# Two-layer network with attention and gated recurrence mixers and product-key expert layers

A Trainium2 kernel in raw Bass, and a series of changes to it. Each change is traced through the code, then its result is given.

The residual `X` stays in SBUF while each layer runs a token mixer and then `peer`, which goes through four token blocks of eight heads with sixteen experts per head. The Vector engine picks the experts, the Pool engine gathers their rows into the eight-row ring `gath`, and the Vector engine takes dot products with the first half of each row. The Scalar engine turns each dot product into a weight on the diagonal matrix `diag`, and the Tensor engine adds `diag` times the second half of the row into PSUM banks 0 and 1. Engines are ordered by semaphores wrapped in `Event`: `at(n)` is `n + prime + 1`, with `prime` 8 for `slot_done` and 2 for most others. Dependent instructions on one engine go through `link`, which raises a chain semaphore and waits for its count.

## The inputs

The reference program's inputs, by name, type and shape:

~~~text
x: float32 [1, 512, 1024]
norm_mix: float32 [2, 1024]
norm_ffn: float32 [2, 1024]
final_norm: float32 [1024]
even_w_in: float32 [1, 1024, 2328]
gmlp_ln_w: float32 [1, 512]
gmlp_w_s: float32 [1, 4, 128, 128]
gmlp_b_s: float32 [1, 4, 128]
nsa_cmp_pos: float32 [1, 32, 64]
nsa_ck_w1: float32 [1, 2048, 128]
nsa_ck_w2: float32 [1, 128, 64]
nsa_cv_w1: float32 [1, 2048, 128]
nsa_cv_w2: float32 [1, 128, 64]
even_w_out: float32 [1, 1024, 1024]
odd_w_in: float32 [1, 1024, 4096]
hgrn_lower_bounds: float32 [2, 1024]
hgrn_norm_w: float32 [1, 1024]
odd_w_out: float32 [1, 1024, 1024]
peer_w_q: float32 [2, 1024, 2048]
peer_keys: float32 [2, 8, 2, 128, 128]
peer_u: float32 [2, 16384, 1024]
peer_v: float32 [2, 16384, 1024]
~~~

## The kernel

This version passes the check below. Parts that the changes do not touch are left out, as marked.

~~~python
import concourse.bass as bass
from concourse import mybir
from contextlib import ExitStack
D_MODEL = 1024
SEQ = 512
DEPTH = 2
P = 128
TB = SEQ // P
KC = D_MODEL // P
EPS = 1e-6
NEG = -1e30
A_GROUPS = 4
B_HEADS = 8
HD = 64
CMP_BLOCK = 32
CMP_STRIDE = 16
N_CMP = (SEQ - CMP_BLOCK) // CMP_STRIDE + 1
W_EVEN = 2328
TM_UV = 1024
TM_ALL = 1304
C_HEADS = 8
LEVELS = 7
P_HEADS = 8
TOPK = 16
NKEYS = 128
ROW = 2 * D_MODEL
NBUF = 8
EARLY = 2
class Event:
    def __init__(self, sem, prime=2):
        self.sem, self.prime = sem, prime
    def at(self, n):
        return n + self.prime + 1
class Chain:
    def __init__(self, eng, sem):
        self.eng, self.sem, self.n = eng, sem, 0
    def __call__(self, ins):
        self.n += 1
        ins.then_inc(self.sem, 1)
        self.eng.wait_ge(self.sem, self.n)
    def reset(self):
        self.eng.sem_clear(self.sem)
        self.n = 0
def build(nc, x, wcol_mix, w_ffn, w_fin, w_even, ln_w, ws_t, b_s, pos, ck1, ck2, cv1, cv2, w_out_e,
# ... lines 45 to 48 left out
    ALU = mybir.AluOpType
    ACT = mybir.ActivationFunctionType
    AXX = mybir.AxisListType.X
    ds = bass.ds
    with ExitStack() as ctx:
        def sb(name, shape, dt=fp32):
            return ctx.enter_context(nc.sbuf_tensor(name, shape, dt))
        def sem(name):
            return ctx.enter_context(nc.semaphore(name))
        events = []
        def event(name, prime=2):
            e = Event(sem(name), prime)
            events.append(e)
            return e
        RA = sb("region_a", [P, KC * W_EVEN])
        RG = sb("region_g", [P, NBUF * ROW])
        RH = sb("region_h", [P, KC * SEQ])
        RC = sb("region_c", [P, 5632])
        X = sb("x_res", [P, TB + 1, D_MODEL])
# ... lines 68 to 78 left out
        PS = ctx.enter_context(nc.psum_tensor("ps", [P, 8, 512], fp32))
        def carve(region, at, *shape):
            n = 1
            for s in shape:
                n *= s
            v = region[:, at:at + n]
            if len(shape) == 2:
                v = v.rearrange("p (a b) -> p a b", a=shape[0])
            if len(shape) == 3:
                v = v.rearrange("p (a b c) -> p a b c", a=shape[0], b=shape[1])
            return v
        def taker(region, start=0):
            at = [start]
            def take(*shape):
                n = 1
                for s in shape:
                    n *= s
                v = carve(region, at[0], *shape)
                at[0] += n
                assert at[0] <= region.shape[1], (at[0], region.shape)
                return v
            return take
# ... lines 101 to 162 left out
        lbraw = sb("lbraw", [P, 2, 8])
        wq = carve(RA, 0, KC, 2 * D_MODEL)
        keysT = carve(RA, KC * 2 * D_MODEL, 2 * P_HEADS, NKEYS)
        gath = carve(RG, 0, NBUF, ROW)
        th = taker(RH)
        XN = th(D_MODEL)
        XN2 = th(D_MODEL)
        hTb = th(KC, P)
        wrow = th(D_MODEL)
        tp = taker(RC)
        diag = tp(NBUF, P)
        q_sb = tp(2, P)
        qT_sb = tp(2, P)
        s1 = tp(2, P)
        s2 = tp(2, P)
        cand = tp(2 * P)
        cand2 = tp(2 * P)
        oneh = tp(2, TOPK, TOPK)
        vtop = tp(2, TOPK)
        itop = tp(2, TOPK).bitcast(u32)
        itopf = tp(2, TOPK)
        best = tp(TOPK)
        bpos = tp(TOPK).bitcast(u32)
        bij = tp(2, TOPK).bitcast(u32)
        bijf = tp(2, TOPK)
        esel = tp(2, TOPK)
        experts = sb("experts", [P, 2 * TOPK], u32)
        gexp = tp(TOPK)
        gate = sb("gate", [P, 2, TOPK])
        gstat = sb("gstat", [P, 4])
        dots = tp(2 * TOPK)
        gact = tp(2 * TOPK)
        wts = tp(2 * TOPK)
        rsb = sb("rsb", [P, 1])
        wfin = level_mask[:].rearrange("p a b -> p (a b)").bitcast(fp32)
        primed = sem("primed")
        consts = sem("consts")
        pool_chain, dve_chain, act_chain = sem("pool_chain"), sem("dve_chain"), sem("act_chain")
        half_set = sem("half_set")
        x_in = [sem(f"x_in{tb}") for tb in range(TB)]
        fm_in, tm_in, wcol_in = sem("fm_in"), sem("tm_in"), sem("wcol_in")
        small_in, w1_in, wout_in = sem("small_in"), sem("w1_in"), sem("wout_in")
        dup_in = sem("dup_in")
        wq_in, ffn_in, lb_in = sem("wq_in"), sem("ffn_in"), sem("lb_in")
        slab_in = [sem("slab_in0"), sem("slab_in1")]
        fin_in, stored = sem("fin_in"), sem("stored")
        xss_ready, xrs_ready = event("xss_ready"), event("xrs_ready")
        ss_ready, rs_ready = event("ss_ready"), event("rs_ready")
        xn_ready, xT_done, hT_ready = event("xn_ready"), event("xT_done"), event("hT_ready")
        fm_done, fm_out = event("fm_done"), event("fm_out")
        tv_done, v_out = event("tv_done"), event("v_out")
        tm_done, uv_out, vsw_out = event("tm_done"), event("uv_out"), event("vsw_out")
        ln_ss, ln_rs, ln_done = event("ln_ss"), event("ln_rs"), event("ln_done")
        mix_done, a_ready, aT_done, aT_out = event("mix_done"), event("a_ready"), event("aT_done"), event("aT_out")
        posb_done, posb_out, hid_done, hid_out, cmp_done, cmp_out = (
            event(n) for n in ("posb_done", "posb_out", "hid_done", "hid_out", "cmp_done", "cmp_out"))
        q_staged, gate_sig = event("q_staged"), event("gate_sig")
        sc_done, z_ready, ec_ready, pc_ready, p_ready, pT_done, pT_out, pv_done, o_ready = (
            event(n) for n in ("sc_done", "z_ready", "ec_ready", "pc_ready", "p_ready", "pT_done", "pT_out",
                               "pv_done", "o_ready"))
        oT_done, oT_out = event("oT_done"), event("oT_out")
        cs_done, pcT_done, pcT_out = event("cs_done"), event("pcT_done"), event("pcT_out")
        wo_done, wo_out = event("wo_done"), event("wo_out")
        pr_done = event("pr_done")
        sig_ready, fg_ready, lf_ready, dd_ready, e_ready, qe_ready, ke_ready, lv_out = (
            event(n) for n in ("sig_ready", "fg_ready", "lf_ready", "dd_ready", "e_ready", "qe_ready",
                               "ke_ready", "lv_out"))
        lv_done = event("lv_done", 4)
        og_final = event("og_final")
        i_out, kds_ready, ebe_ready, kd_ready, kdT_done, kdT_out, kv_done, s_ready, oi_done, osq_ready = (
            event(n) for n in ("i_out", "kds_ready", "ebe_ready", "kd_ready", "kdT_done", "kdT_out", "kv_done",
                               "s_ready", "oi_done", "osq_ready"))
        oss_ready, ors_ready, og_ready, ogT_done, ogT_out = (
            event(n) for n in ("oss_ready", "ors_ready", "og_ready", "ogT_done", "ogT_out"))
        qk_ready, ig_free = event("qk_ready"), event("ig_free")
        pxn_ready, pxT_done, pxT_out = event("pxn_ready"), event("pxT_done"), event("pxT_out")
        rq_done, rq_out, rqT_done, rqT_out, rs_done, rs_out = (
            event(n) for n in ("rq_done", "rq_out", "rqT_done", "rqT_out", "rs_done", "rs_out"))
        routed, gexp_in, gexp_out = event("routed"), event("gexp_in"), event("gexp_out")
        dots_ready, diag_ready = event("dots_ready"), event("diag_ready")
        slot_done = event("slot_done", NBUF)
        acc_done, acc_out = event("acc_done"), event("acc_out")
        gathered = [sem(f"gathered{i}") for i in range(NBUF)]
        block = ctx.enter_context(nc.Block())
        def after(eng, ev, n):
            v = ev.at(n)
            if isinstance(v, int):
                eng.wait_ge(ev.sem, v)
            else:
                r = eng.to_reg(v)
                eng.wait_ge(primed, 1)
                eng.wait_ge(ev.sem, r)
        def reached(eng, s, v):
            if isinstance(v, int):
                eng.wait_ge(s, v)
            else:
                r = eng.to_reg(v)
                eng.wait_ge(primed, 1)
                eng.wait_ge(s, r)
        def bc(ap, n):
            shape = list(ap.shape)
            return ap.unsqueeze(len(shape)).broadcast_to(shape + [n])
        def bmid(ap, n):
            return ap.unsqueeze(1).broadcast_to([ap.shape[0], n, ap.shape[1]])
        def v3(ap, a):
            return ap.rearrange("p (a b) -> p a b", a=a)
        UNITS = 8
        def unit(i):
            return i // 2, i % 2
        OUT_BANKS = (0, 6, 0, 2)
        LAYER_SLOTS = TB * P_HEADS * TOPK
        LAYER_UNITS = TB * P_HEADS
# ... lines 275 to 327 left out
        def _(pool):
# ... lines 329 to 336 left out
            def inverse_root(src, dst, n, count):
                link(g.tensor_scalar(dst, src, 1.0 / count, EPS, ALU.mult, ALU.add))
                link(g.tensor_tensor(dst, dst, half[:, 0:n], ALU.pow))
# ... lines 340 to 378 left out
            def peer(layer):
# ... lines 380 to 383 left out
                def gathers(up):
                    for e in range(2):
                        after(pool, routed, up * 2 + (e + layer * (LAYER_UNITS + 1)))
                        for k in range(TOPK):
                            after(pool, slot_done, up * (2 * TOPK) + (e * TOPK + k - NBUF + layer * LAYER_SLOTS))
                            g.indirect_dma_start(
                                out=gath[:, k % NBUF, :], out_offset=None, in_=tab,
                                in_offset=bass.IndirectOffsetOnAxis(
                                    ap=experts[:, e * TOPK + k:e * TOPK + k + 1], axis=0),
                            ).then_inc(gathered[k % NBUF], 16)
                pool.wait_ge(wo_done.sem, wo_done.at(layer * TB + TB - 1))
                gathers(0)
# ... lines 396 to 425 left out
        def _(act):
# ... lines 427 to 430 left out
            for ch in range(8):
                act.wait_ge(fm_done.sem, fm_done.at(ch))
                dst = qT[:, ch, :] if ch < 4 else (kvc[:, ch - 4, :] if ch < 6 else kT[:, ch - 6, :])
                a.activation(dst, PS[:, 6 + ch % 2, :], ACT.Copy).then_inc(fm_out.sem, 1)
            def gmlp_out(tb):
                act.wait_ge(aT_done.sem, aT_done.at(tb))
                a.activation(mixT[:, 0:4, tb * P:(tb + 1) * P], v3(PS[:, 7, :], 4), ACT.Copy).then_inc(aT_out.sem, 1)
            for tb in range(TB):
                act.wait_ge(tv_done.sem, tv_done.at(tb))
                act.wait_ge(ln_done.sem, ln_done.at(tb - 1))
                a.activation(gv, PS[:, 3 * (tb % 2) + 1, :], ACT.Gelu_apprx_tanh).then_inc(v_out.sem, 1)
                if tb:
                    gmlp_out(tb - 1)
                act.wait_ge(tm_done.sem, tm_done.at(tb))
                act.wait_ge(a_ready.sem, a_ready.at(tb - 1))
                a.activation(gu, PS[:, 3 * (tb % 2), :], ACT.Gelu_apprx_tanh).then_inc(uv_out.sem, 1)
                a.activation(vsw[:, tb, :, :], PS[:, 3 * (tb % 2) + 2, 0:256].rearrange("p (a b) -> p a b", a=2),
                             ACT.Copy)
                a.activation(gates[:, tb, :], PS[:, 3 * (tb % 2) + 2, 256:280], ACT.Copy).then_inc(vsw_out.sem, 1)
                if tb == 0:
                    act.wait_ge(posb_done.sem, posb_done.at(0))
# ... lines 452 to 458 left out
                    a.activation(kcmp[:], PS[:, 3, 0:N_CMP], ACT.Copy)
                    a.activation(vcmp[:], PS[0:N_CMP, 4, 0:2 * HD], ACT.Copy).then_inc(cmp_out.sem, 1)
            act.wait_ge(vsw_out.sem, vsw_out.at(TB - 1))
            link(a.activation(gates.rearrange("p a b -> p (a b)"), gates.rearrange("p a b -> p (a b)"), ACT.Sigmoid))
            act.sem_inc(gate_sig.sem, 1)
            gmlp_out(TB - 1)
            with act.Fori(0, 4) as c:
# ... lines 466 to 469 left out
                a.activation(pc.rearrange("p a b c -> p (a b c)"), pc.rearrange("p a b c -> p (a b c)"), ACT.Exp,
                             scale=0.125).then_inc(ec_ready.sem, 1)
                def exps(i):
                    qb, e = unit(i)
                    par, nk = i % 2, (qb + 1) * P
                    after(act, z_ready, c * (UNITS + 1) + (i + 1))
                    after(act, pT_done, c * UNITS + (i - 2))
                    for br in range(2):
                        last = a.activation(ps_[:, par, br * SEQ:br * SEQ + nk], zs[:, par, br * SEQ:br * SEQ + nk],
                                            ACT.Exp, bias=nmax[:, par, br:br + 1], scale=0.125,
                                            accum_out=sums[:, par, br:br + 1])
                    last.then_inc(p_ready.sem, 1)
                exps(0)
                after(act, pcT_done, c)
                a.activation(pcT[:, :, :, :].rearrange("p a b c -> p a (b c)"),
                             PS[0:N_CMP, 6:8, :], ACT.Copy).then_inc(pcT_out.sem, 1)
                for i in range(UNITS):
                    qb, e = unit(i)
# ... lines 488 to 490 left out
                    a.activation(pTs[:, par, :].rearrange("p (a b) -> p a b", a=2)[:, :, 0:nk], PS[:, 4:6, 0:nk],
                                 ACT.Copy).then_inc(pT_out.sem, 1)
                    if i + 1 < UNITS:
                        exps(i + 1)
                after(act, oT_done, c)
                a.activation(mixT[:, ds(c + 4, 1), :].rearrange("p a b -> p (a b)"), PS[:, 4, :],
                             ACT.Copy).then_inc(oT_out.sem, 1)
            def peer(layer):
                U0, S0, B0 = layer * LAYER_UNITS, layer * LAYER_SLOTS, layer * (TB + 1)
                Q0, R0 = layer * (LAYER_UNITS + 2), layer * (LAYER_UNITS + 1)
                def soft(r):
                    after(act, gexp_in, r)
                    a.activation(gexp, best, ACT.Exp, bias=gstat[:, 0:1],
                                 accum_out=gstat[:, 1:2]).then_inc(gexp_out.sem, 1)
                def weigh(e, k, slot):
                    q = e * TOPK + k
                    after(act, dots_ready, slot)
                    link(a.activation(gact[:, q:q + 1], dots[:, q:q + 1], ACT.Gelu_apprx_tanh))
                    link(a.activation(wts[:, q:q + 1], gact[:, q:q + 1], ACT.Copy, scale=gate[:, e, k:k + 1]))
                    after(act, slot_done, slot - NBUF)
                    a.activation(diag[:, k % NBUF, :], ident, ACT.Copy,
                                 scale=wts[:, q:q + 1]).then_inc(diag_ready.sem, 1)
                def queries_out(r):
                    after(act, rq_done, r)
                    a.activation(q_sb, v3(PS[:, 4, 0:256], 2), ACT.Copy).then_inc(rq_out.sem, 1)
                def transposed_queries_out(r):
                    after(act, rqT_done, r)
                    a.activation(qT_sb, v3(PS[:, 5, 0:256], 2), ACT.Copy).then_inc(rqT_out.sem, 1)
                link.reset()
                act.wait_ge(pxT_done.sem, pxT_done.at(B0))
                for j in range(2):
                    i = a.activation(hTb[:, 4 * j:4 * j + 4, :], v3(PS[:, 2 + j, :], 4), ACT.Copy)
                i.then_inc(pxT_out.sem, 1)
                queries_out(Q0)
                transposed_queries_out(Q0)
                soft(R0)
                queries_out(Q0 + 1)
                transposed_queries_out(Q0 + 1)
                def pair(b, u, last):
                    for e in range(2):
                        after(act, routed, u + (e + R0))
                        for k in range(TOPK):
                            weigh(e, k, u * TOPK + (e * TOPK + k + S0))
                            if last and e == 0 and k == 0:
                                after(act, pxT_done, b + (B0 + 1))
                                after(act, rq_done, u + (Q0 + 1))
                                for j in range(2):
                                    i = a.activation(hTb[:, 4 * j:4 * j + 4, :], v3(PS[:, 2 + j, :], 4), ACT.Copy)
                                i.then_inc(pxT_out.sem, 1)
                            if k == 3:
                                soft(u + (e + 1 + R0))
                            if k == 6:
                                queries_out(u + (e + 2 + Q0))
                            if k == 8:
                                transposed_queries_out(u + (e + 2 + Q0))
                        link.reset()
                with act.Fori(0, TB) as b:
                    with act.Fori(0, P_HEADS // 2 - 1) as hp:
                        pair(b, b * P_HEADS + hp * 2, False)
                    pair(b, b * P_HEADS + (P_HEADS - 2), True)
            peer(0)
            link.reset()
            link(a.activation(lb[:, 0, :], lb[:, 1, :], ACT.Sigmoid))
            act.sem_inc(lf_ready.sem, 1)
            def sigmoids(h):
                after(act, pr_done, h)
                a.activation(sigm, PS[:, 1, :], ACT.Sigmoid)
                a.activation(dE[:, 0, :], PS[:, 0, :], ACT.Sigmoid).then_inc(sig_ready.sem, 1)
                gi = PS[:, 2:4, :].rearrange("p a (b c) -> p (a b) c", b=2)
                a.activation(v3(iS, 4), gi[:, :, 0:P], ACT.Copy)
                a.activation(v3(dE[:, 1, :], 4), gi[:, :, P:2 * P], ACT.Sigmoid).then_inc(i_out.sem, 1)
            def head_pair(hp, final):
                for e in range(2):
# ... lines 564 to 572 left out
                    after(act, kdT_done, h)
                    a.activation(kdT, PS[:, 6, :], ACT.Copy).then_inc(kdT_out.sem, 1)
                    after(act, oi_done, h)
                    a.activation(v3(eb, 4), v3(PS[:, 6, :], 4), ACT.Square).then_inc(osq_ready.sem, 1)
                    if not (final and e == 1):
                        sigmoids(h + 1)
                    after(act, ogT_done, h)
                    a.activation(mixT[:, ds(h, 1), :].rearrange("p a b -> p (a b)"), PS[:, 7, :],
                                 ACT.Copy).then_inc(ogT_out.sem, 1)
            sigmoids(0)
            with act.Fori(0, C_HEADS // 2 - 1) as hp:
# ... lines 584 to 587 left out
        def _(dve):
# ... lines 589 to 616 left out
            for tb in range(TB):
# ... lines 618 to 626 left out
                dve.wait_ge(ln_rs.sem, ln_rs.at(tb))
                v.tensor_tensor(v3(gvn, 4), v3(gvn, 4), bc(rstd[:, 4:8], P), ALU.mult).then_inc(ln_done.sem, 1)
                dve.wait_ge(mix_done.sem, mix_done.at(tb))
                dve.wait_ge(uv_out.sem, uv_out.at(tb))
                for gr in range(A_GROUPS):
                    last = v.scalar_tensor_tensor(gsq[:, gr * P:(gr + 1) * P], PS[:, 6, gr * P:(gr + 1) * P],
                                                  bs_sb[:, gr:gr + 1], gu[:, gr * P:(gr + 1) * P], ALU.add, ALU.mult)
                last.then_inc(a_ready.sem, 1)
                dve.wait_ge(aT_done.sem, aT_done.at(tb))
            link.reset()
# ... lines 637 to 693 left out
            def final_norm(b):
                v.scalar_tensor_tensor(X[:, b, :], X[:, b, :], final_rstd[:, b:b + 1], wfin, ALU.mult, ALU.mult
                                       ).then_inc(og_final.sem, 1)
            def residual(layer, tb, mark):
                dve.wait_ge(wo_done.sem, wo_done.at(layer * TB + tb))
                p = OUT_BANKS[tb]
                link(v.tensor_tensor(X[:, tb, :].rearrange("p (a b) -> p a b", a=2),
                                     X[:, tb, :].rearrange("p (a b) -> p a b", a=2), PS[:, p:p + 2, :], ALU.add))
                dve.sem_inc(wo_out.sem, 1)
                link(v.tensor_tensor_reduce(out=XN, in0=X[:, tb, :], in1=X[:, tb, :], scale=1.0,
                                            scalar=0.0, op0=ALU.mult, op1=ALU.add, accum_out=stat[:, tb:tb + 1]))
                if mark:
                    dve.sem_inc(ss_ready.sem, 1)
            def peer(layer):
# ... lines 708 to 712 left out
                def prologue(b):
                    link(v.tensor_copy(rsb[:], rstd[:, ds(b, 1)]))
                    link(v.scalar_tensor_tensor(XN2, X[:, ds(b, 1), :].rearrange("p a d -> p (a d)"), rsb[:], wrow,
                                                ALU.mult, ALU.mult))
                    dve.sem_inc(pxn_ready.sem, 1)
                def first8(vals, idx, src):
                    link(v.max(vals[:, 0:8], src))
                    link(v.max_index(idx[:, 0:8], vals[:, 0:8], src))
                def without8(vals, src, spare):
                    link(v.match_replace(spare, vals[:, 0:8], src, -3e38))
                def next8(vals, idx, spare):
                    link(v.max(vals[:, 8:16], spare))
                    link(v.max_index(idx[:, 8:16], vals[:, 8:16], spare))
                def scores_in(r):
                    after(dve, rs_done, r)
                    link(v.tensor_copy(s1, v3(PS[:, 6, 0:256], 2)))
                    dve.sem_inc(rs_out.sem, 1)
                    first8(vtop[:, 0, :], itop[:, 0, :], s1[:, 0, :])
                def scores_1():
                    without8(vtop[:, 0, :], s1[:, 0, :], s2[:, 0, :])
                    next8(vtop[:, 0, :], itop[:, 0, :], s2[:, 0, :])
                def scores_2():
                    first8(vtop[:, 1, :], itop[:, 1, :], s1[:, 1, :])
                    without8(vtop[:, 1, :], s1[:, 1, :], s2[:, 1, :])
                def scores_3():
                    next8(vtop[:, 1, :], itop[:, 1, :], s2[:, 1, :])
                    link(v.tensor_copy(itopf, itop))
                def sums_of_pairs():
                    link(v.tensor_tensor(v3(cand, TOPK), bc(vtop[:, 0, :], TOPK), bmid(vtop[:, 1, :], TOPK), ALU.add))
                    link(v.max(best[:, 0:8], cand))
                def best_1():
                    link(v.max_index(bpos[:, 0:8], best[:, 0:8], cand))
                    without8(best, cand, cand2)
                def best_2():
                    next8(best, bpos, cand2)
                    link(v.tensor_scalar(gstat[:, 0:1], best[:, 0:1], -1.0, None, ALU.mult))
                    dve.sem_inc(gexp_in.sem, 1)
                def places():
                    link(v.tensor_scalar(bij[:, 0, :], bpos, 4, None, ALU.logical_shift_right))
                    link(v.tensor_scalar(bij[:, 1, :], bpos, 15, None, ALU.bitwise_and))
                    link(v.tensor_copy(bijf, bij))
                def looked_up(p):
                    oh = oneh[:, p, :, :]
                    link(v.tensor_tensor(oh, bc(bijf[:, p, :], TOPK), bmid(iota16[:], TOPK), ALU.is_equal))
                    link(v.tensor_tensor(oh, oh, bmid(itopf[:, p, :], TOPK), ALU.mult))
                    link(v.tensor_reduce(esel[:, p, :], oh, AXX, ALU.add))
                def gates_of(e, r, slots):
                    link(v.scalar_tensor_tensor(experts[:, e * TOPK:(e + 1) * TOPK], esel[:, 0, :], float(NKEYS),
                                                esel[:, 1, :], ALU.mult, ALU.add))
                    after(dve, gexp_out, r)
                    link(v.reciprocal(gstat[:, 2:3], gstat[:, 1:2]))
                    after(dve, diag_ready, slots)
                    link(v.tensor_scalar(gate[:, e, :], gexp, gstat[:, 2:3], None, ALU.mult))
                    dve.sem_inc(routed.sem, 1)
                link(v.tensor_copy(rsb[:], rstd[:, 0:1]))
                link(v.scalar_tensor_tensor(XN2, X[:, 0, :], rsb[:], wrow, ALU.mult, ALU.mult))
                dve.sem_inc(pxn_ready.sem, 1)
                residual(layer, 1, False)
                scores_in(Q0)
                scores_1()
                scores_2()
                scores_3()
                sums_of_pairs()
                best_1()
                best_2()
                places()
                looked_up(0)
                looked_up(1)
                gates_of(0, R0, S0 - 1)
                residual(layer, 2, False)
                residual(layer, 3, True)
                scores_in(Q0 + 1)
                scores_1()
                scores_2()
                scores_3()
                link.reset()
                def dot_product(u, e, k):
                    buf = k % NBUF
                    rounds = TOPK // NBUF
                    reached(dve, gathered[buf], u * (16 * rounds) + 16 * (rounds * (U0 + e) + k // NBUF + 1))
                    q = e * TOPK + k
                    v.tensor_tensor_reduce(out=gath[:, buf, 0:D_MODEL], in0=gath[:, buf, 0:D_MODEL], in1=XN,
                                           scale=1.0, scalar=0.0, op0=ALU.mult, op1=ALU.add,
                                           accum_out=dots[:, q:q + 1]).then_inc(dots_ready.sem, 1)
                def pair(b, u, first, last):
                    for e in range(2):
                        for k in range(TOPK):
                            if not (first and e == 0 and k < EARLY):
                                dot_product(u, e, k)
                            if last and e == 0 and k == 0:
                                dve.wait_ge(rs_ready.sem, rs_ready.at(1 + 3 * layer))
                                prologue(b + 1)
                            if k == 0:
                                sums_of_pairs()
                            if k == 1:
                                best_1()
                            if k == 2:
                                best_2()
                            if k == 3:
                                places()
                            if k == 4:
                                looked_up(0)
                            if k == 5:
                                looked_up(1)
                            if k == 6:
                                gates_of(1 - e, u + (e + 1 + R0), u * TOPK + (e * TOPK + S0 - 1))
                            if k == 12:
                                scores_in(u + (e + 2 + Q0))
                            if k == 13:
                                scores_1()
                            if k == 14:
                                scores_2()
                            if k == 15:
                                scores_3()
                        link.reset()
                def one_block(b, final):
                    pair(b, b * P_HEADS, True, False)
                    with dve.Fori(1, P_HEADS // 2 - 1) as hp:
                        pair(b, b * P_HEADS + hp * 2, False, False)
                    pair(b, b * P_HEADS + (P_HEADS - 2), False, True)
                    if not final:
                        link(v.tensor_copy(XN, XN2))
                        for k in range(EARLY):
                            dot_product(b * P_HEADS + P_HEADS, 0, k)
                    if final and layer == DEPTH - 1:
                        dve.wait_ge(fin_in, 16)
                        dve.wait_ge(rs_ready.sem, rs_ready.at(5))
                        for done in range(TB - 1):
                            final_norm(done)
                    after(dve, acc_done, b + layer * TB)
                    xb = X[:, ds(b, 1), :].rearrange("p a (c d) -> p (a c) d", c=2)
                    link(v.tensor_tensor(v3(XN2, 2), xb, PS[:, 0:2, :], ALU.add))
                    dve.sem_inc(acc_out.sem, 1)
                    link(v.tensor_copy(xb, v3(XN2, 2)))
                    link(v.tensor_tensor_reduce(out=XN2, in0=XN2, in1=XN2, scale=1.0, scalar=0.0, op0=ALU.mult,
                                                op1=ALU.add, accum_out=rsb[:]))
                    link(v.tensor_copy(stat[:, ds(b, 1)], rsb[:]))
                    link.reset()
                link(v.tensor_copy(XN, XN2))
                for k in range(EARLY):
                    dot_product(0, 0, k)
                link.reset()
                with dve.Fori(0, TB - 1) as b:
                    one_block(b, False)
                dve.sem_inc(ss_ready.sem, 1)
                one_block(TB - 1, True)
# ... lines 859 to 862 left out
            link(v.memset(scan_keep[:], 1.0))
            link(v.memset(v3(scan_keep[:], TB)[:, :, 0:1], 0.0))
            link(v.memset(attn, 0.0))
            link(v.memset(qE, 0.0))
            link(v.memset(kE, 0.0))
            dve.wait_ge(lf_ready.sem, lf_ready.at(0))
            dve.wait_ge(lb_in, 16)
            link(v.tensor_scalar(lb[:, 1, :], lb[:, 0, :], -1.0, 1.0, ALU.mult, ALU.add))
            link.reset()
            with dve.Fori(0, C_HEADS // 2) as hp:
                for e in range(2):
# ... lines 874 to 876 left out
                    after(dve, sig_ready, h)
                    link(v.tensor_scalar(fg, sigm, lbst[:, 1, 0:1], lbst[:, 0, 0:1], ALU.mult, ALU.add))
                    link(v.tensor_scalar(kk, fg, -1.0, 1.0, ALU.mult, ALU.add))
                    link(v.tensor_scalar(fg, fg, 2.0 ** -63, None, ALU.max))
                    dve.sem_inc(fg_ready.sem, 1)
# ... lines 882 to 886 left out
                    def distance(lev):
                        n = 1 << lev
                        b_ = bb.rearrange(halves, h=2, l=n)
                        d_ = dE[:, lev % 2, :].rearrange(halves, h=2, l=n)
                        ref = b_[:, :, 0, n - 1:n].broadcast_to([P, SEQ // (2 * n), n])
                        if lev >= 2:
                            after(dve, ke_ready, h * LEVELS + (lev - 2))
                            after(dve, qe_ready, h * LEVELS + (lev - 2))
                        link(v.tensor_tensor(d_[:, :, 0, :], ref, b_[:, :, 0, :], ALU.subtract))
                        v.tensor_tensor(d_[:, :, 1, :], b_[:, :, 1, :], ref, ALU.subtract).then_inc(dd_ready.sem, 1)
                    def evacuate(lev):
                        after(dve, lv_done, h * (LEVELS + 1) + lev)
                        link(v.copy_predicated(v3(attn, 4), bmid(level_mask[:, lev, :], 4),
                                               v3(PS[:, 4 + lev % 2, :], 4)))
                        dve.sem_inc(lv_out.sem, 1)
# ... lines 902 to 938 left out
                    after(dve, ors_ready, h)
                    v.tensor_tensor(v3(ob, 4), v3(ob, 4), bc(rstd[:, 4:8], P), ALU.mult).then_inc(og_ready.sem, 1)
                    after(dve, ogT_done, h)
                    link.reset()
# ... lines 943 to 946 left out
        def _(pe):
            t = nc.tensor
            pe.wait_ge(primed, 1)
            def transposes(layer):
                for tb in range(TB):
                    n = layer * TB + tb
                    pe.wait_ge(xn_ready.sem, xn_ready.at(n))
                    pe.wait_ge(hT_ready.sem, hT_ready.at(n - 1))
                    for c in range(KC):
                        i = t.transpose(PS[:, c // 4, (c % 4) * P:(c % 4 + 1) * P], xnS[:, tb % 2, c * P:(c + 1) * P],
                                        ident)
                    i.then_inc(xT_done.sem, 1)
# ... lines 959 to 970 left out
            def token_major(tb, j):
                if j == 1:
                    pe.wait_ge(uv_out.sem, uv_out.at(tb - 2))
                    pe.wait_ge(vsw_out.sem, vsw_out.at(tb - 2))
                c0, c1 = ((0, 512), (512, 1024), (1024, TM_ALL))[j]
                for c in range(KC):
                    i = t.matmul(PS[:, 3 * (tb % 2) + j, 0:c1 - c0], hT[:, c, tb * P:(tb + 1) * P], We[:, c, c0:c1],
                                 start=c == 0, stop=c == KC - 1)
                if j != 2:
                    i.then_inc((tm_done if j == 0 else tv_done).sem, 1)
# ... lines 981 to 985 left out
            J = CMP_BLOCK // 2
# ... lines 987 to 1025 left out
                def scores(i):
                    qb, e = unit(i)
                    par, nk = i % 2, (qb + 1) * P
                    after(pe, z_ready, c * (UNITS + 1) + (i - 1) if i >= 2 else c * (UNITS + 1) + (i - 2))
                    r = slice(e * HD, (e + 1) * HD)
                    for br in range(2):
                        k_ = t.matmul(PS[:, 2 * par + br, 0:nk], qst[r, qb * P:(qb + 1) * P], kT[r, br, 0:nk],
                                      start=True, stop=True)
                    k_.then_inc(sc_done.sem, 1)
# ... lines 1035 to 1076 left out
            def project_out(layer, w, tb, js):
                for j in js:
                    for c in range(KC):
                        i = t.matmul(PS[:, OUT_BANKS[tb] + j, :], mixT[:, c, tb * P:(tb + 1) * P],
                                     w[:, c, j * 512:(j + 1) * 512], start=c == 0, stop=c == KC - 1)
                if 1 in js:
                    i.then_inc(wo_done.sem, 1)
            def peer(layer):
                U0, S0, B0 = layer * LAYER_UNITS, layer * LAYER_SLOTS, layer * (TB + 1)
                Q0, R0 = layer * (LAYER_UNITS + 2), layer * (LAYER_UNITS + 1)
                def block_transposes(n):
                    after(pe, pxn_ready, n)
                    for c in range(KC):
                        i = t.transpose(PS[:, 2 + c // 4, (c % 4) * P:(c % 4 + 1) * P], XN2[:, c * P:(c + 1) * P],
                                        ident)
                    i.then_inc(pxT_done.sem, 1)
                def queries(hcol, c0, c1):
                    for c in range(c0, c1):
                        i = t.matmul(PS[:, 4, 0:256], hTb[:, c, :], wq[:, c, ds(hcol * 256, 256)],
                                     start=c == 0, stop=c == KC - 1)
                    if c1 == KC:
                        i.then_inc(rq_done.sem, 1)
                def transposed_queries(r):
                    after(pe, rq_out, r)
                    for p in range(2):
                        i = t.transpose(PS[:, 5, p * P:(p + 1) * P], q_sb[:, p, :], ident)
                    i.then_inc(rqT_done.sem, 1)
                def scores(r, hcol):
                    after(pe, rqT_out, r)
                    after(pe, rs_out, r - 1)
                    for p in range(2):
                        i = t.matmul(PS[:, 6, p * P:(p + 1) * P], qT_sb[:, p, :],
                                     keysT[:, ds(hcol * 2 + p, 1), :].rearrange("p a b -> p (a b)"),
                                     start=True, stop=True)
                    i.then_inc(rs_done.sem, 1)
                def route(r, hcol):
                    queries(hcol, 0, KC)
                    transposed_queries(r)
                    scores(r, hcol)
                def zero_products(start, stop):
                    for j in range(2):
                        i = t.matmul(PS[:, j, :], ident_z[0:1, P:2 * P], alibi[0:1, :], start=start, stop=stop)
                    return i
                def pair(b, u, hcol, first, last):
                    for e in range(2):
                        r = u + (e + 2 + Q0)
                        h = e if last else hcol + (e + 2)
                        for k in range(TOPK):
                            if first and e == 0 and k == 0:
                                after(pe, acc_out, b + (layer * TB - 1))
                                zero_products(True, False)
                            if last and e == 0 and k == 0:
                                block_transposes(b + (B0 + 1))
                            if 2 <= k < 6:
                                if last and e == 0 and k == 2:
                                    after(pe, pxT_out, b + (B0 + 1))
                                queries(h, (k - 2) * 2, (k - 1) * 2)
                            if k == 8:
                                transposed_queries(r)
                            if k == 10:
                                scores(r, h)
                            after(pe, diag_ready, u * TOPK + (e * TOPK + k + S0))
                            for j in range(2):
                                i = t.matmul(PS[:, j, :], diag[:, k % NBUF, :],
                                             gath[:, k % NBUF, D_MODEL + j * 512:D_MODEL + (j + 1) * 512],
                                             start=False, stop=False)
                            i.then_inc(slot_done.sem, 1)
                w = (w_out_sb, wo_odd)[layer]
                pe.wait_ge(wout_in, 16 * (layer + 1))
                if layer == 0:
                    pe.wait_ge(oT_out.sem, oT_out.at(3))
                else:
                    pe.wait_ge(ogT_out.sem, ogT_out.at(C_HEADS - 1))
                project_out(layer, w, 0, (0, 1))
                project_out(layer, w, 1, (0, 1))
# ... lines 1152 to 1162 left out
                with pe.Fori(0, TB) as b:
                    pair(b, b * P_HEADS, 0, True, False)
                    with pe.Fori(1, P_HEADS // 2 - 1) as hp:
                        pair(b, b * P_HEADS + hp * 2, hp * 2, False, False)
                    pair(b, b * P_HEADS + (P_HEADS - 2), P_HEADS - 2, False, True)
                    zero_products(False, True).then_inc(acc_done.sem, 1)
            peer(0)
            pe.wait_ge(acc_out.sem, acc_out.at(TB - 1))
            transposes(1)
            pe.wait_ge(hT_ready.sem, hT_ready.at(2 * TB - 1))
            def projections(W, part, parts):
# ... lines 1174 to 1189 left out
                if part == parts - 1:
                    last.then_inc(pr_done.sem, 1)
            FIRST = 3
            SHARES = FIRST + LEVELS + 1 + 4
            def head_pair(hp, final):
                for e in range(2):
                    h = hp * 2 + e
                    W = slab[:, 1 - e, :].rearrange("p (c n) -> p c n", c=KC)
                    more = not (final and e == 1)
                    def share(n):
                        if more:
                            if n == SHARES // 2:
                                after(pe, ig_free, h)
                            projections(W, n, SHARES)
# ... lines 1204 to 1255 left out
def kernel(**inputs):
# ... lines 1257 to 1260 left out
    def arr(name):
        return np.asarray(inputs[name])
    def chunks(w):
        return w.reshape(-1, 128, w.shape[-1]).transpose(1, 0, 2)
# ... lines 1265 to 1272 left out
    def two_positions(w):
        return w.reshape(16, 2, 64, -1).transpose(1, 2, 0, 3).reshape(128, 16, -1)
# ... lines 1275 to 1302 left out
    for name, a in data.items():
        a = np.ascontiguousarray(a)
        arrays[f"in_{name}_dram"] = a
        args[name] = nc.dram_tensor(f"in_{name}_dram", a.shape, mb.dt.from_np(a.dtype), kind="ExternalInput").ap()
    args["out"] = nc.dram_tensor("out_0_dram", (512, 1024), mb.dt.float32, kind="ExternalOutput").ap()
# ... lines 1308 to 1312 left out
~~~

## The check

Each version is built for the chip and then run in the instruction-level simulator with its race detector on. The run must end, and the outputs must be finite and agree with the reference within bounds. A version can fail by a data race (a PSUM bank conflict among them), a semaphore race, a deadlock, NaN or inf, wrong values, a read of memory that it has not written, or a refusal by the build. The simulator fills memory that was never written with NaN and refuses most reads of bytes that still belong to an earlier tile.

## Change 1, to the kernel above

~~~diff
--- before.py
+++ after.py
@@ -26,6 +26,9 @@
 ROW = 2 * D_MODEL
 NBUF = 8
 EARLY = 2
+BY_VECTOR = (5, 13)
+BY_TENSOR = tuple(k for k in range(TOPK) if k not in BY_VECTOR)
+NT, NV = len(BY_TENSOR), len(BY_VECTOR)
 class Event:
     def __init__(self, sem, prime=2):
         self.sem, self.prime = sem, prime
@@ -194,6 +197,7 @@
         gact = tp(2 * TOPK)
         wts = tp(2 * TOPK)
         rsb = sb("rsb", [P, 1])
+        own = tp(D_MODEL)
         wfin = level_mask[:].rearrange("p a b -> p (a b)").bitcast(fp32)
         primed = sem("primed")
         consts = sem("consts")
@@ -240,6 +244,7 @@
             event(n) for n in ("rq_done", "rq_out", "rqT_done", "rqT_out", "rs_done", "rs_out"))
         routed, gexp_in, gexp_out = event("routed"), event("gexp_in"), event("gexp_out")
         dots_ready, diag_ready = event("dots_ready"), event("diag_ready")
+        weight_ready, own_added = event("weight_ready"), event("own_added")
         slot_done = event("slot_done", NBUF)
         acc_done, acc_out = event("acc_done"), event("acc_out")
         gathered = [sem(f"gathered{i}") for i in range(NBUF)]
@@ -502,12 +507,16 @@
                     after(act, gexp_in, r)
                     a.activation(gexp, best, ACT.Exp, bias=gstat[:, 0:1],
                                  accum_out=gstat[:, 1:2]).then_inc(gexp_out.sem, 1)
-                def weigh(e, k, slot):
+                def weigh(u, e, k):
                     q = e * TOPK + k
-                    after(act, dots_ready, slot)
+                    after(act, dots_ready, u * TOPK + (q + S0))
                     link(a.activation(gact[:, q:q + 1], dots[:, q:q + 1], ACT.Gelu_apprx_tanh))
-                    link(a.activation(wts[:, q:q + 1], gact[:, q:q + 1], ACT.Copy, scale=gate[:, e, k:k + 1]))
-                    after(act, slot_done, slot - NBUF)
+                    w = a.activation(wts[:, q:q + 1], gact[:, q:q + 1], ACT.Copy, scale=gate[:, e, k:k + 1])
+                    if k in BY_VECTOR:
+                        w.then_inc(weight_ready.sem, 1)
+                        return
+                    link(w)
+                    after(act, slot_done, u * TOPK + (q + S0 - NBUF))
                     a.activation(diag[:, k % NBUF, :], ident, ACT.Copy,
                                  scale=wts[:, q:q + 1]).then_inc(diag_ready.sem, 1)
                 def queries_out(r):
@@ -530,7 +539,7 @@
                     for e in range(2):
                         after(act, routed, u + (e + R0))
                         for k in range(TOPK):
-                            weigh(e, k, u * TOPK + (e * TOPK + k + S0))
+                            weigh(u, e, k)
                             if last and e == 0 and k == 0:
                                 after(act, pxT_done, b + (B0 + 1))
                                 after(act, rq_done, u + (Q0 + 1))
@@ -778,7 +787,7 @@
                 places()
                 looked_up(0)
                 looked_up(1)
-                gates_of(0, R0, S0 - 1)
+                gates_of(0, R0, U0 * NT - 1)
                 residual(layer, 2, False)
                 residual(layer, 3, True)
                 scores_in(Q0 + 1)
@@ -794,6 +803,12 @@
                     v.tensor_tensor_reduce(out=gath[:, buf, 0:D_MODEL], in0=gath[:, buf, 0:D_MODEL], in1=XN,
                                            scale=1.0, scalar=0.0, op0=ALU.mult, op1=ALU.add,
                                            accum_out=dots[:, q:q + 1]).then_inc(dots_ready.sem, 1)
+                def weighted(u, e, k):
+                    q, nth = e * TOPK + k, BY_VECTOR.index(k)
+                    after(dve, weight_ready, u * NV + (e * NV + nth + NV * U0))
+                    row = gath[:, k % NBUF, D_MODEL:ROW]
+                    link(v.scalar_tensor_tensor(own, row, wts[:, q:q + 1], own, ALU.mult, ALU.add))
+                    dve.sem_inc(own_added.sem, 1)
                 def pair(b, u, first, last):
                     for e in range(2):
                         for k in range(TOPK):
@@ -815,7 +830,7 @@
                             if k == 5:
                                 looked_up(1)
                             if k == 6:
-                                gates_of(1 - e, u + (e + 1 + R0), u * TOPK + (e * TOPK + S0 - 1))
+                                gates_of(1 - e, u + (e + 1 + R0), u * NT + (e * NT + U0 * NT - 1))
                             if k == 12:
                                 scores_in(u + (e + 2 + Q0))
                             if k == 13:
@@ -824,8 +839,11 @@
                                 scores_2()
                             if k == 15:
                                 scores_3()
+                            if k - 1 in BY_VECTOR:
+                                weighted(u, e, k - 1)
                         link.reset()
                 def one_block(b, final):
+                    link(v.memset(own, 0.0))
                     pair(b, b * P_HEADS, True, False)
                     with dve.Fori(1, P_HEADS // 2 - 1) as hp:
                         pair(b, b * P_HEADS + hp * 2, False, False)
@@ -841,8 +859,9 @@
                             final_norm(done)
                     after(dve, acc_done, b + layer * TB)
                     xb = X[:, ds(b, 1), :].rearrange("p a (c d) -> p (a c) d", c=2)
-                    link(v.tensor_tensor(v3(XN2, 2), xb, PS[:, 0:2, :], ALU.add))
+                    link(v.tensor_tensor(v3(XN2, 2), v3(own, 2), PS[:, 0:2, :], ALU.add))
                     dve.sem_inc(acc_out.sem, 1)
+                    link(v.tensor_tensor(XN2, XN2, xb.rearrange("p a b -> p (a b)"), ALU.add))
                     link(v.tensor_copy(xb, v3(XN2, 2)))
                     link(v.tensor_tensor_reduce(out=XN2, in0=XN2, in1=XN2, scale=1.0, scalar=0.0, op0=ALU.mult,
                                                 op1=ALU.add, accum_out=rsb[:]))
@@ -1135,7 +1154,12 @@
                                 transposed_queries(r)
                             if k == 10:
                                 scores(r, h)
-                            after(pe, diag_ready, u * TOPK + (e * TOPK + k + S0))
+                            if k in BY_VECTOR:
+                                after(pe, own_added, u * NV + (e * NV + BY_VECTOR.index(k) + NV * U0))
+                                t.matmul(PS[:, 0, 0:1], ident_z[0:1, P:2 * P], alibi[0:1, 0:1], start=False,
+                                         stop=False).then_inc(slot_done.sem, 1)
+                                continue
+                            after(pe, diag_ready, u * NT + (e * NT + BY_TENSOR.index(k) + U0 * NT))
                             for j in range(2):
                                 i = t.matmul(PS[:, j, :], diag[:, k % NBUF, :],
                                              gath[:, k % NBUF, D_MODEL + j * 512:D_MODEL + (j + 1) * 512],
~~~

The change has the Vector engine add slots 5 and 13 of each sixteen into a buffer `own`, while the Tensor engine marks them with a one-column zero matmul. Two things are to be checked: whether each `slot_done` increment follows every read of that slot's `gath` row, and whether the `diag_ready`, `weight_ready` and `own_added` waits match the increments made for the two kinds of slot.

For k 5 and 13, `weighted` runs at k 6 and 14. It reads `gath[:, k % NBUF, D_MODEL:ROW]` under `link`, so the add is complete before `dve.sem_inc(own_added.sem, 1)`. The Tensor engine waits for that count and raises `slot_done` on the zero matmul itself. The Trainium skill's TensorE page states that matmuls end in program order, so the count covers earlier slots too. The gather of slot 13 into row 5 needs slot 5's count, released in iteration 6 after a weight that the Scalar engine makes before its `queries_out` at k 6, so no circle forms. The zero matmul uses the operands of `zero_products`, and `own` is cleared per block and added once.

`NT` is 14 and `NV` is 2. Per half, `weigh` raises `diag_ready` 14 times and `weight_ready` twice, and `BY_TENSOR.index(k)` and `BY_VECTOR.index(k)` number exactly those. In layer 1, `U0 * NT - 1` is 447, so the wait is for 450; layer 0 leaves 2 + 32 × 14 = 450. Inside the loop, `gates_of` waits for the previous half's slot 15, and the Vector engine has already waited for slot 13's weight. Both places hold.

Verdict: it passes the check.

Result: the version passed the check.

## Change 2, to the kernel above

~~~diff
--- before.py
+++ after.py
@@ -543,7 +543,6 @@
                                 queries_out(u + (e + 2 + Q0))
                             if k == 8:
                                 transposed_queries_out(u + (e + 2 + Q0))
-                        link.reset()
                 with act.Fori(0, TB) as b:
                     with act.Fori(0, P_HEADS // 2 - 1) as hp:
                         pair(b, b * P_HEADS + hp * 2, False)
~~~

The change removes the `link.reset()` that ended each half of the Scalar engine's `pair` in `peer`. Two things are to be checked: whether each `link` wait in the `act.Fori` bodies needs an increment from its own instruction in every iteration, and whether `gact` and `wts` are complete before the next activation in `weigh` reads them.

`Chain` counts while the program is built: each `link` adds one to `self.n` and emits `self.eng.wait_ge(self.sem, self.n)`. `peer` resets the chain before its loops, and `weigh` links two activations per slot, so the inner loop's pair of 32 slots carries the fixed waits 1 to 64. That body is built once, but `act.Fori(0, P_HEADS // 2 - 1)` runs it three times per block. With nothing clearing the semaphore between halves, `act_chain` stands at 64 when the second trip starts. Every wait from 1 to 64 is then already met, so none needs its own instruction's increment.

In that trip the Gelu of e 0, k 0 writes `gact[:, 0:1]`, and the next activation reads it to write `wts`. Only the wait for count 1 stands between them, and it passes at once. Queue order does not help: the Trainium skill's VectorE page reports a ScalarE accumulator output read stale as the next op's `scale` operand when no semaphore separates them. The `diag` activation has the same fault with `wts` and count 2, one instruction later. The read of `gact` is unordered after its write.

Verdict: it fails with a data race.

Result: the version failed with a data race.

~~~text
RaceCondition: Single-core race (core 0)
READ(region_c) without proper synchronization with prior op WRITE(region_c) which is Activation instruction #256, but this READ is only synchronized with Activation instructions through #254.
Prior Instruction I-1509 : ACT Activation wait:S[dots_ready]>=R[Activation_tmp_1505] out=[dt.float32@region_c_set+3344:[[5632, 128], [1, 1]]] in=[dt.float32@region_c_set+3312:[[5632, 128], [1, 1]], 0, 1, 0] func=ActivationFunctionType.Gelu_apprx_tanh  update:S[act_chain]++1
Current Instruction I-1511 : ACT Activation wait:S[act_chain]>=1 out=[dt.float32@region_c_set+3376:[[5632, 128], [1, 1]]] in=[dt.float32@region_c_set+3344:[[5632, 128], [1, 1]], 0, dt.float32@gate_set:[[32, 128], [1, 1]], 0] func=ActivationFunctionType.Copy  update:S[act_chain]++1
~~~

## Change 3, to the kernel above

~~~diff
--- before.py
+++ after.py
@@ -239,7 +239,7 @@
         rq_done, rq_out, rqT_done, rqT_out, rs_done, rs_out = (
             event(n) for n in ("rq_done", "rq_out", "rqT_done", "rqT_out", "rs_done", "rs_out"))
         routed, gexp_in, gexp_out = event("routed"), event("gexp_in"), event("gexp_out")
-        dots_ready, diag_ready = event("dots_ready"), event("diag_ready")
+        dots_ready, gelu_ready, diag_ready = event("dots_ready"), event("gelu_ready"), event("diag_ready")
         slot_done = event("slot_done", NBUF)
         acc_done, acc_out = event("acc_done"), event("acc_out")
         gathered = [sem(f"gathered{i}") for i in range(NBUF)]
@@ -505,11 +505,7 @@
                 def weigh(e, k, slot):
                     q = e * TOPK + k
                     after(act, dots_ready, slot)
-                    link(a.activation(gact[:, q:q + 1], dots[:, q:q + 1], ACT.Gelu_apprx_tanh))
-                    link(a.activation(wts[:, q:q + 1], gact[:, q:q + 1], ACT.Copy, scale=gate[:, e, k:k + 1]))
-                    after(act, slot_done, slot - NBUF)
-                    a.activation(diag[:, k % NBUF, :], ident, ACT.Copy,
-                                 scale=wts[:, q:q + 1]).then_inc(diag_ready.sem, 1)
+                    a.activation(gact[:, q:q + 1], dots[:, q:q + 1], ACT.Gelu_apprx_tanh).then_inc(gelu_ready.sem, 1)
                 def queries_out(r):
                     after(act, rq_done, r)
                     a.activation(q_sb, v3(PS[:, 4, 0:256], 2), ACT.Copy).then_inc(rq_out.sem, 1)
@@ -528,7 +524,6 @@
                 transposed_queries_out(Q0 + 1)
                 def pair(b, u, last):
                     for e in range(2):
-                        after(act, routed, u + (e + R0))
                         for k in range(TOPK):
                             weigh(e, k, u * TOPK + (e * TOPK + k + S0))
                             if last and e == 0 and k == 0:
@@ -543,7 +538,6 @@
                                 queries_out(u + (e + 2 + Q0))
                             if k == 8:
                                 transposed_queries_out(u + (e + 2 + Q0))
-                        link.reset()
                 with act.Fori(0, TB) as b:
                     with act.Fori(0, P_HEADS // 2 - 1) as hp:
                         pair(b, b * P_HEADS + hp * 2, False)
@@ -756,12 +750,11 @@
                     link(v.tensor_tensor(oh, bc(bijf[:, p, :], TOPK), bmid(iota16[:], TOPK), ALU.is_equal))
                     link(v.tensor_tensor(oh, oh, bmid(itopf[:, p, :], TOPK), ALU.mult))
                     link(v.tensor_reduce(esel[:, p, :], oh, AXX, ALU.add))
-                def gates_of(e, r, slots):
+                def gates_of(e, r):
                     link(v.scalar_tensor_tensor(experts[:, e * TOPK:(e + 1) * TOPK], esel[:, 0, :], float(NKEYS),
                                                 esel[:, 1, :], ALU.mult, ALU.add))
                     after(dve, gexp_out, r)
                     link(v.reciprocal(gstat[:, 2:3], gstat[:, 1:2]))
-                    after(dve, diag_ready, slots)
                     link(v.tensor_scalar(gate[:, e, :], gexp, gstat[:, 2:3], None, ALU.mult))
                     dve.sem_inc(routed.sem, 1)
                 link(v.tensor_copy(rsb[:], rstd[:, 0:1]))
@@ -778,7 +771,7 @@
                 places()
                 looked_up(0)
                 looked_up(1)
-                gates_of(0, R0, S0 - 1)
+                gates_of(0, R0)
                 residual(layer, 2, False)
                 residual(layer, 3, True)
                 scores_in(Q0 + 1)
@@ -794,11 +787,21 @@
                     v.tensor_tensor_reduce(out=gath[:, buf, 0:D_MODEL], in0=gath[:, buf, 0:D_MODEL], in1=XN,
                                            scale=1.0, scalar=0.0, op0=ALU.mult, op1=ALU.add,
                                            accum_out=dots[:, q:q + 1]).then_inc(dots_ready.sem, 1)
+                def weigh(u, e, k):
+                    slot, q = u * TOPK + (e * TOPK + k + S0), (e % 2) * TOPK + k
+                    after(dve, gelu_ready, slot)
+                    after(dve, slot_done, slot - NBUF)
+                    v.tensor_scalar(diag[:, k % NBUF, :], ident, gact[:, q:q + 1], gate[:, e % 2, k:k + 1],
+                                    ALU.mult, ALU.mult).then_inc(diag_ready.sem, 1)
                 def pair(b, u, first, last):
                     for e in range(2):
                         for k in range(TOPK):
                             if not (first and e == 0 and k < EARLY):
                                 dot_product(u, e, k)
+                            if k:
+                                weigh(u, e, k - 1)
+                            elif not (first and e == 0):
+                                weigh(u, e - 1, TOPK - 1)
                             if last and e == 0 and k == 0:
                                 dve.wait_ge(rs_ready.sem, rs_ready.at(1 + 3 * layer))
                                 prologue(b + 1)
@@ -815,7 +818,7 @@
                             if k == 5:
                                 looked_up(1)
                             if k == 6:
-                                gates_of(1 - e, u + (e + 1 + R0), u * TOPK + (e * TOPK + S0 - 1))
+                                gates_of(1 - e, u + (e + 1 + R0))
                             if k == 12:
                                 scores_in(u + (e + 2 + Q0))
                             if k == 13:
@@ -824,6 +827,8 @@
                                 scores_2()
                             if k == 15:
                                 scores_3()
+                        if last and e == 1:
+                            weigh(u, 1, TOPK - 1)
                         link.reset()
                 def one_block(b, final):
                     pair(b, b * P_HEADS, True, False)
~~~

The change leaves only the Gelu of `weigh` on the Scalar engine and has the Vector engine build `diag` one slot later, dropping the Scalar engine's `routed` wait and the `diag_ready` wait of `gates_of`. Two things are to be checked: whether the Vector engine's `gelu_ready` and `slot_done` waits can always be met without a cycle, and whether `gate` and `gact` hold each slot's values until its `weigh` reads them.

Iteration k issues `dot_product(u, e, k)` and then `weigh(u, e, k - 1)`. The Gelu of slot s needs `dots_ready` of s, raised earlier on the Vector queue. Its `diag` needs `slot_done` of s - 8, which rests on a `diag` built about eight iterations before. The dot product of s + 1 needs the row of s - 7, whose `diag` was built several iterations before. On the Scalar engine, `queries_out` at k 6 needs queries that the Tensor engine issues at k 5, behind slot 4, built in iteration 5. `transposed_queries_out` at k 8 likewise needs transposes behind slot 7, built in iteration 8, and the `last` pair's `pxT_done` wait needs `prologue(b + 1)`, which follows the build of the previous slot 15. Each of these waits points backwards.

Slot 15 is built at k 0 of the next half, where at e 0 the argument e - 1 = -1 gives `e % 2` 1 and q 31; the `last` pair builds its own, so each slot is built once. `gates_of(1 - e, ...)` at k 6 rewrites the gate half whose final reader was issued at k 0 or before the half began, and writer and readers share the Vector queue with links between. The Scalar engine no longer reads `gate`, so the dropped waits guarded nothing left. A `gact` column is rewritten 32 slots later, behind the `dots_ready` of a dot product issued after its reader.

Verdict: it passes the check.

Result: the version passed the check.

## Change 4, on top of change 1

~~~diff
--- before.py
+++ after.py
@@ -830,7 +830,7 @@
                             if k == 5:
                                 looked_up(1)
                             if k == 6:
-                                gates_of(1 - e, u + (e + 1 + R0), u * NT + (e * NT + U0 * NT - 1))
+                                gates_of(1 - e, u + (e + 1 + R0), u * TOPK + (e * TOPK + S0 - 1))
                             if k == 12:
                                 scores_in(u + (e + 2 + Q0))
                             if k == 13:
@@ -1154,12 +1154,12 @@
                                 transposed_queries(r)
                             if k == 10:
                                 scores(r, h)
+                            after(pe, diag_ready, u * TOPK + (e * TOPK + k + S0))
                             if k in BY_VECTOR:
-                                after(pe, own_added, u * NV + (e * NV + BY_VECTOR.index(k) + NV * U0))
-                                t.matmul(PS[:, 0, 0:1], ident_z[0:1, P:2 * P], alibi[0:1, 0:1], start=False,
-                                         stop=False).then_inc(slot_done.sem, 1)
+                                nth = u * len(BY_VECTOR) + (e * len(BY_VECTOR) + BY_VECTOR.index(k) + len(BY_VECTOR) * U0)
+                                after(pe, own_added, nth)
+                                pe.sem_inc(slot_done.sem, 1)
                                 continue
-                            after(pe, diag_ready, u * NT + (e * NT + BY_TENSOR.index(k) + U0 * NT))
                             for j in range(2):
                                 i = t.matmul(PS[:, j, :], diag[:, k % NBUF, :],
                                              gath[:, k % NBUF, D_MODEL + j * 512:D_MODEL + (j + 1) * 512],
~~~

The change makes the Tensor engine and the in-loop `gates_of` count `diag_ready` by `TOPK` per half, and replaces the zero matmul with `pe.sem_inc` on `slot_done`. Two things are to be checked: whether the Scalar engine's `weigh` raises `diag_ready` as often as these waits require, and whether `slot_done` raised by `pe.sem_inc` implies that earlier slots' matmuls have finished.

`weigh` still returns before `diag` for k 5 and 13, so `diag_ready` rises 14 times per half while the Tensor engine counts 16. In the first half, slot 5 waits for the sixth increment, which slot 6 supplies, so the engine gets through. In the second half, slot 4 asks for index 20, the 21st increment, which belongs to slot 7. The Scalar engine reaches slot 7 only past `queries_out` at k 6, which waits for `rq_done` from queries the Tensor engine issues at k 5, after slot 4. That is a circle, but it lies in the second half.

Slot 5 of the first half comes earlier. It waits for `own_added` and issues `pe.sem_inc(slot_done.sem, 1)`, meant to move the count from 13 to 14. The waits of slots 0 to 7 on `slot_done` are met by the eight primes, so no chain behind slot 5 contains the end of slots 0 to 4. No matmul carries this increment, so it can fire while theirs are in flight and supply the count 9 that the gather of slot 8 takes as slot 0's end. That gather would overwrite row 0 during its read.

Verdict: it fails with a semaphore race.

Result: the version failed with a semaphore race.

~~~text
SemaphoreRace: PE (I-8700) increments semaphore 213:slot_done from 13 to 14 and is not ordered after Pool (I-396)'s wait for it >= 9, which can be met by PE (I-8657) (incremented it to 9) and also by this update: on hardware the wait may pass after either.
~~~
